# A change to a kernel

A Trainium2 kernel in raw Bass. Each change is traced through the code before it is run; then its result is given, and at the end why.

## The inputs

From the reference program:

~~~python
D_MODEL = 1024
BATCH = 1
SEQ = 512
DEPTH = 2
GRID_W = 64
CTX_LEN = 256
HEAD_DIM = 64
NORM_EPS = 1e-6
ROPE_BASE = 10000.0
POOL_WIDTH = 512
POOL_GROUPS = 4
POOL_WINDOWS = (2, 4, 8, 16)
POOL_GROUP_W = POOL_WIDTH // POOL_GROUPS
NA_HEADS = 8
NA_KH = 8
NA_KW = 16
NA_QC = 16
NA_KC = 32
SWA_HEADS = 8
SWA_KV_HEADS = 2
SWA_WINDOW = 128
SWA_BLOCK = 128
PEER_HEADS = 8
PEER_NKEYS = 128
PEER_EXPERTS = PEER_NKEYS * PEER_NKEYS
PEER_DKEY = 256
PEER_TOPK = 16
PEER_CHUNK = 128
NA_WIDTH = NA_HEADS * HEAD_DIM
SWA_Q_WIDTH = SWA_HEADS * HEAD_DIM
SWA_KV_WIDTH = SWA_KV_HEADS * HEAD_DIM
OFF_KN = 0
OFF_VN = OFF_KN + NA_WIDTH
OFF_KW = OFF_VN + NA_WIDTH
OFF_VW = OFF_KW + SWA_KV_WIDTH
CTX_KV_COLS = OFF_VW + SWA_KV_WIDTH
OFF_QN = CTX_KV_COLS
OFF_QW = OFF_QN + NA_WIDTH
OFF_A = OFF_QW + SWA_Q_WIDTH
OFF_G = OFF_A + POOL_WIDTH
IN_COLS = OFF_G + 3 * D_MODEL
kernel_name = 'hybrid_pool_natten_swa_peer_dit'
_drawn_inputs = setup_inputs
def setup_inputs(seed: int = 0) -> dict:
    key = jax.random.key(seed)
    ks = jax.random.split(key, 24)
    f32 = jnp.float32
    nrm = lambda k, shape, s: jax.random.normal(k, shape, f32) * s
    return {
        'x': nrm(ks[0], (BATCH, SEQ, D_MODEL), 1.0),
        'c': nrm(ks[1], (BATCH, D_MODEL), 1.0),
        'ctx': nrm(ks[2], (BATCH, CTX_LEN, D_MODEL), 1.0),
        'c_ctx': nrm(ks[3], (D_MODEL,), 1.0),
        'ada_w': nrm(ks[4], (DEPTH, D_MODEL, 6 * D_MODEL), D_MODEL ** -0.5),
        'ada_b': nrm(ks[5], (DEPTH, 6 * D_MODEL), 0.02),
        'norm1_g': 1.0 + nrm(ks[6], (DEPTH, D_MODEL), 0.02),
        'norm2_g': 1.0 + nrm(ks[7], (DEPTH, D_MODEL), 0.02),
        'w_in': nrm(ks[8], (DEPTH, D_MODEL, IN_COLS), D_MODEL ** -0.5),
        'pool_w': nrm(ks[9], (DEPTH, POOL_GROUPS, POOL_GROUP_W, POOL_GROUP_W), POOL_GROUP_W ** -0.5),
        'pool_scale': 1.0 + nrm(ks[10], (DEPTH, POOL_WIDTH), 0.1),
        'na_rpb': nrm(ks[11], (DEPTH, NA_HEADS, 2 * NA_KH - 1, 2 * NA_KW - 1), 0.1),
        'swa_sink': nrm(ks[12], (DEPTH, SWA_HEADS), 0.5),
        'w_branch_a': nrm(ks[13], (DEPTH, POOL_WIDTH, D_MODEL), POOL_WIDTH ** -0.5),
        'w_branch_b': nrm(ks[14], (DEPTH, NA_WIDTH, D_MODEL), NA_WIDTH ** -0.5),
        'w_branch_c': nrm(ks[15], (DEPTH, SWA_Q_WIDTH, D_MODEL), SWA_Q_WIDTH ** -0.5),
        'w_out': nrm(ks[16], (DEPTH, D_MODEL, D_MODEL), D_MODEL ** -0.5),
        'peer_wq': nrm(ks[17], (DEPTH, D_MODEL, PEER_HEADS * PEER_DKEY), D_MODEL ** -0.5),
        'peer_keys': nrm(ks[18], (DEPTH, PEER_HEADS, 2, PEER_NKEYS, PEER_DKEY // 2), (PEER_DKEY // 2) ** -0.5),
        'peer_u': nrm(ks[19], (DEPTH, PEER_EXPERTS, D_MODEL), D_MODEL ** -0.5),
        'peer_v': nrm(ks[20], (DEPTH, PEER_EXPERTS, D_MODEL), 0.5),
        'final_g': 1.0 + nrm(ks[21], (D_MODEL,), 0.02),
    }
def setup_inputs(seed=0):
    import zlib
    import numpy as np
    out = dict(_drawn_inputs(seed))
    spreads = {}
    factors = {'swa_sink': 8.0, 'final_g': 7.55, 'na_rpb': 2.688}
    for name, (base, spread) in spreads.items():
        noise = np.random.default_rng([zlib.crc32(name.encode()), seed]).standard_normal(out[name].shape)
        drawn = base * np.exp(spread * noise) if base else spread * noise
        out[name] = __import__('jax').numpy.asarray(drawn.astype(out[name].dtype))
    for name, factor in factors.items():
        out[name] = (out[name] * factor).astype(out[name].dtype)
    return out
~~~

## The kernel

This version passes the check below. Parts that the changes do not touch are left out, as marked.

~~~python
from contextlib import ExitStack, contextmanager
import concourse.bass as bass
from concourse import mybir
F32 = mybir.dt.float32
U32 = mybir.dt.uint32
ALU = mybir.AluOpType
ACT = mybir.ActivationFunctionType
AX = mybir.AxisListType
P = 128
D = 1024
KB = D // P
DEPTH = 2
SEQ, CTX = 512, 256
TOK = SEQ + CTX
LT, CT = SEQ // P, CTX // P
NT = LT + CT
GRID_W, QC, KC = 64, 16, 32
ROWS = SEQ // GRID_W
NCB = GRID_W // QC
HD = 64
PAIRS = 4
TW = 48
MODS = 6 * D
MCH = MODS // 512
AR = 4
POOLS = (2, 4, 8, 16)
PADL = 8
PADW = PADL + SEQ + PADL + PADL + CTX + PADL
HEADS, TOPK, NKEYS = 8, 16, 128
RING = 8
ITS = HEADS
SCALE = HD ** -0.5
EPS = 1e-6
LOW = -3.0e38
MASKED = -1.0e30
DB = KB // 2
def live_tiles(l):
    return NT if l < DEPTH - 1 else LT
def token_groups(l):
    return [(0, SEQ), (SEQ, CTX)] if l < DEPTH - 1 else [(0, SEQ)]
def key_start(n):
    return min(max(n * QC - 8, 0), GRID_W - KC)
class Steps:
    def __init__(self, eng, sem):
        self.eng, self.sem, self.n, self.at = eng, sem, 0, 0
    def done(self, instruction, held=None):
        instruction.then_inc(self.sem, 1)
        self.n += 1
        self.eng.wait_ge(self.sem, self.at + self.n)
        if held:
            self.eng.sem_inc(held, 1)
    @contextmanager
    def loop(self, count, per):
        first, outer = self.n, self.at
        with self.eng.Fori(0, count) as i:
            self.at = outer + i * per
            yield i
            assert self.n - first == per, f"the loop takes {self.n - first} steps"
        self.at = outer
        self.n = first + count * per
def build(nc, t):
    with ExitStack() as ctx:
        sb = lambda name, shape, dt=F32: ctx.enter_context(nc.sbuf_tensor(name, shape, dt))
        sem = lambda name: ctx.enter_context(nc.semaphore(name))
        per_layer = lambda name: [sem(f"{name}{l}") for l in range(DEPTH)]
        X = sb("X", [P, NT, D])
        H = sb("H", [P, NT, D])
        arena = sb("arena", [P, 33280])
# ... lines 69 to 81 left out
        PS = ctx.enter_context(nc.psum_tensor("PS", [P, 8, 512], F32))
        PSF = PS[:].rearrange("p b n -> p (b n)")
        def view(at, *dims):
            n = 1
            for d in dims:
                n *= d
            v = arena[:, at:at + n]
            if len(dims) == 2:
                return v.rearrange("p (a b) -> p a b", b=dims[1])
            if len(dims) == 3:
                return v.rearrange("p (a b c) -> p a b c", b=dims[1], c=dims[2])
            return v
        hT = view(27136, KB, TOK)
        qwT = view(0, PAIRS, TOK)
        kwT = view(3072, 2, TOK)
        Vw = view(4608, NT, P)
        VN = view(5376, 10, 512)
        oT = [view(10496 + 3072 * b, PAIRS, TOK) for b in range(3)]
        w_tok = view(10496, 10240)
        vn_st = view(20736, 2, 512)
        kdup = view(21760, 2, 2 * P)
        q_rot = view(22272, 2, 512)
        r_tmp = view(23296, 512)
        k_rot = view(23808, P)
        wqk = view(19712, 2, KB, P)
        k_st = view(21760, TOK)
        q_st = view(22528, TOK)
        prob = view(23296, 2, 640)
        probT = view(24576, 2, 5 * P)
        v_st = view(25856, 10, P)
        vw_st = view(5376, NT, P)
        q_2nd = view(26112, TOK)
        rpbT = H[:].rearrange("p a b -> p (a b)")[:, 0:8 * ROWS * TW].rearrange(
            "p (h r w) -> p h r w", h=8, r=ROWS)
# ... lines 116 to 132 left out
        U = view(12544, RING, D)
        V = view(12544 + RING * D, RING, D)
# ... lines 135 to 178 left out
        s_wqk = sem("s_wqk")
        a_z, a_zc, a_sk = sem("a_z"), sem("a_zc"), sem("a_sk")
        a_s, a_nm, a_p, a_n, a_t, a_pt, a_v, a_o, a_oc = [
            sem(x) for x in ("a_s", "a_nm", "a_p", "a_n", "a_t", "a_pt", "a_v", "a_o", "a_oc")]
# ... lines 183 to 196 left out
        def before(l, per):
            return sum(per(m) for m in range(l))
        NORM_TILES = [n for l in range(DEPTH) for n in (NT, live_tiles(l))] + [LT]
        HT_TILES = NORM_TILES[:-1] + [0]
# ... lines 201 to 210 left out
        NA, SWA = 0, 1
# ... lines 212 to 225 left out
        UN = [len(units(l, NA)) for l in range(DEPTH)]
        ZN = [4, 3]
        def unit_base(l, kind):
            return 2 + sum(2 * PAIRS * UN[m] for m in range(l)) + kind * PAIRS * UN[l]
        def z_base(l):
            return 1 + sum(PAIRS * ZN[m] for m in range(l))
        def q_tokens(kind, what, n):
            if what == "ctx":
                return lambda ap: ap[:, SEQ + n * P:SEQ + (n + 1) * P]
            if kind == SWA:
                return lambda ap: ap[:, n * P:(n + 1) * P]
            return lambda ap: ap[:, 0:SEQ].rearrange("p (r c) -> p r c", c=GRID_W)[:, :, n * QC:(n + 1) * QC]
        def flow(l, kind):
            return [(pp, x) for pp in range(1 + kind) for x in units(l, kind)]
        def bodies(eng, kind, body):
            if kind == SWA:
                with eng.Fori(0, 2) as g:
                    body(g * 2, g, False)
            else:
                with eng.Fori(0, PAIRS - 1) as p:
                    body(p, None, True)
                body(PAIRS - 1, None, False)
        def rounds(eng, l, body, steps=None, per=0):
            n = HEADS * live_tiles(l)
            body(0, 0, True, False)
            with (steps.loop((n - 2) // 2, 2 * per) if steps else eng.Fori(0, (n - 2) // 2)) as i:
                body(i * 2 + 1, 1, False, False)
                body(i * 2 + 2, 0, False, False)
            body(n - 1, 1, False, True)
        block = ctx.enter_context(nc.Block())
        @block.sync
        def _(sp):
# ... lines 258 to 263 left out
            for dst, name in ((ident, "ident"), (rope_cos, "rope_cos"), (rope_sin, "rope_sin"),
                              (na_mask, "na_mask"), (swa_mask, "swa_mask"), (iota, "iota"), (csil, "cc")):
                sp.dma_start(dst[:], t[name]).then_inc(s_const, 16)
            sp.dma_start(X[:, 0:LT, :], t["x"][0].rearrange("(t p) d -> p t d", p=P)).then_inc(s_x, 16)
            sp.dma_start(X[:, LT:NT, :], t["ctx"][0].rearrange("(t p) d -> p t d", p=P)).then_inc(s_x, 16)
# ... lines 269 to 276 left out
            def rows(l, which, parts, signal):
                for v in range(2):
                    for part in parts:
                        dst = gt[:, v] if part == 2 else modb[:, 2 * v + part]
                        for a in range(2):
                            row = t["mods_d"][l * MCH + 2 * (3 * which + part) + a, v:v + 1, :]
                            sp.dma_start(dst[:, a * 512:(a + 1) * 512], row.to_broadcast([P, 512])).then_inc(signal, 16)
            def shifts_scales(i):
                rows(i // 2, i % 2, (0, 1), n_in[i])
            def gate_rows(i):
                rows(i // 2, i % 2, (2,), s_gt)
            for r in range(AR):
                sp.wait_ge(s_mst[r], 1 + 16 * DEPTH * MCH // AR)
            shifts_scales(0)
            for l in range(DEPTH):
                if l:
                    sp.wait_ge(f_acc, 2 + it_base[l])
                sp.dma_start(sinks[:], t["sink"][l:l + 1, :].to_broadcast([P, 8])).then_inc(s_sink[l], 16)
                o = 0
                for c, n in enumerate((512, 256, 512)):
                    sp.dma_start(w_tok[:, o:o + KB * n], t["w_tok"][l, :, o:o + KB * n]).then_inc(s_wt[l][c], 16)
                    o += KB * n
                gate_rows(2 * l)
                for i in range(NT):
                    sp.wait_ge(s_vst, l * NT + i + 1)
                    sp.dma_start(t["vn_d"][l, i * P:(i + 1) * P, :], vn_st[:, i % 2, :]).then_inc(s_vout[i % 2], 16)
                for r in range(2):
                    sp.wait_ge(s_vout[r], 16 * (l + 1) * NT // 2)
                grid = t["vn_d"][l, 0:SEQ, :].rearrange("(r c) d -> r c d", c=GRID_W)
                for n in range(NCB):
                    for half in range(2):
                        for r in range(4):
                            sp.dma_start(VN[r * KC:(r + 1) * KC, 2 * n + half, :],
                                         grid[4 * half + r, key_start(n):key_start(n) + KC, :]).then_inc(s_vn[l], 16)
                for i in range(CT):
                    sp.dma_start(VN[:, 8 + i, :], t["vn_d"][l, SEQ + i * P:SEQ + (i + 1) * P, :]).then_inc(s_vn[l], 16)
                sp.wait_ge(n_t, c_base[2 * l + 1])
                sp.dma_start(rpbT, t["rpb"][l]).then_inc(s_rpb[l], 16)
                sp.wait_ge(s_tz[0], (l + 1) * NT)
                sp.wait_ge(s_tz[1], (l + 1) * NT)
                sp.wait_ge(s_tz[2], q_base[l + 1])
                with sp.Fori(0, PAIRS) as p:
                    sp.wait_ge(a_z, z_base(l) + p * ZN[l])
                    sp.dma_start(wqk, t["wqk"][p + l * PAIRS]).then_inc(s_wqk, 16)
                shifts_scales(2 * l + 1)
                sp.wait_ge(a_oc, unit_base(l, SWA))
                sp.dma_start(wpool, t["pool_w"][l]).then_inc(p_in, 16)
                sp.dma_start(pscale, t["pool_scale"][l]).then_inc(p_in, 16)
                for g in range(PAIRS):
                    if g >= 2:
                        sp.wait_ge(p_z, l * PAIRS + g - 1)
                    sp.dma_start(wa[:, g % 2], t["wa"][l, g]).then_inc(p_w[g % 2], 16)
                    if g:
# ... lines 330 to 361 left out
        def _(pe):
            pe.wait_ge(s_silu, 1)
            with pe.Fori(0, DEPTH * MCH // AR) as i:
                for r in range(AR):
                    pe.wait_ge(s_ada[r], 32 * i + 32)
                    pe.wait_ge(s_mod, AR * i + max(1, r - 2))
                    for k in range(KB):
                        mm = pe.matmul(PS[0:2, r, :], csil[:, k, :], ada[r][:, k, :], start=k == 0, stop=k == KB - 1)
                    mm.then_inc(s_mz, 1)
            def norm(i, tiles):
                for k in range(tiles):
                    pe.wait_ge(n_h, n_base[i] + k + 1)
                    for half in range(2):
                        x = 2 * k + half
                        if x >= 4:
                            pe.wait_ge(n_c, c_base[i] + x - 3)
                        for b in range(4):
                            mm = pe.transpose(PS[:, x % 4, b * P:(b + 1) * P],
                                              H[:, k, (4 * half + b) * P:(4 * half + b + 1) * P], ident[:])
                        mm.then_inc(n_t, 1)
            def tokens(l):
                nt = live_tiles(l)
                pe.wait_ge(n_c, c_base[2 * l + 1])
                def turn(k):
                    pe.wait_ge(s_kd, l * NT + k + 1)
                    if k:
                        pe.wait_ge(s_bc, bt_base[l] + k + min(k, nt))
                    for g in range(2):
                        mm = pe.transpose(PS[:, 6, g * P:(g + 1) * P], kdup[:, k % 2, g * P:(g + 1) * P], ident[:])
                    mm.then_inc(s_bt, 1)
                    if k < nt:
                        pe.wait_ge(s_qd, q_base[l] + k + 1)
                        for b in range(PAIRS):
                            mm = pe.transpose(PS[:, 7, b * P:(b + 1) * P], q_rot[:, k % 2, b * P:(b + 1) * P], ident[:])
                        mm.then_inc(s_bt, 1)
                for k in range(NT):
                    o = 0
                    for c, n in enumerate((512, 256, 512)):
# ... lines 400 to 412 left out
                        for kb in range(KB):
                            mm = pe.matmul(PS[:, 3 * (k % 2) + c, 0:n], hT[:, kb, k * P:(k + 1) * P], w[:, kb, :],
                                           start=kb == 0, stop=kb == KB - 1)
                        mm.then_inc(s_tz[c], 1)
                    if k:
                        turn(k - 1)
                turn(NT - 1)
                pe.wait_ge(s_vst, (l + 1) * NT)
                pe.wait_ge(s_bc, bt_base[l + 1])
            def attention(l, kind):
                todo = flow(l, kind)
                U = len(todo)
                def z(p, bank):
                    side, (t0, n) = 1 - bank // 2, ((0, SEQ), (SEQ, CTX))[bank % 2]
                    if bank == 0:
                        pe.wait_ge(s_wqk, p * 16 + 16 * (l * PAIRS + 1))
                    for k in range(KB):
                        mm = pe.matmul(PS[:, bank, 0:n], wqk[:, side, k, :], hT[:, k, t0:t0 + n],
                                       start=k == 0, stop=k == KB - 1)
                    mm.then_inc(a_z, 1)
                def body(p, g, more):
                    if kind == NA:
                        pe.wait_ge(a_zc, p * ZN[l] + (z_base(l) + ZN[l]))
                    else:
                        pe.wait_ge(a_sk, g * 3 + 3 * (2 * l + 1))
                    ub = p * UN[l] + unit_base(l, kind)
                    for u in range(U + 3 + more):
                        if u < U:
                            pp, (what, hh, n, s0) = todo[u]
                            ks, qs = k_st[hh * HD:(hh + 1) * HD], (q_st, q_2nd)[pp][hh * HD:(hh + 1) * HD]
                            at = 1024 * (u % 2)
                            lhs = qs[:, (SEQ if what == "ctx" else 0) + n * P:(SEQ if what == "ctx" else 0) + (n + 1) * P]
                            if u >= 2:
                                pe.wait_ge(a_p, ub + (u - 1))
                            if what == "lat":
                                if kind == NA:
                                    rhs = ks[:, 0:SEQ].rearrange("p (r c) -> p r c", c=GRID_W)[
                                        :, :, key_start(n):key_start(n) + KC]
                                else:
                                    rhs = ks[:, max(n - 1, 0) * P:min(n + 2, LT) * P]
                                pe.matmul(PSF[:, at + s0:at + 512], lhs, rhs, start=True, stop=True)
                            pe.matmul(PSF[:, at + 512:at + 768], lhs, ks[:, SEQ:TOK], start=True, stop=True).then_inc(a_s, 1)
                        w = u - 3
                        if 0 <= w < U:
                            pp, (what, hh, n, s0) = todo[w]
                            blocks = (768 - s0) // P
                            pe.wait_ge(a_pt, ub + (w + 1))
                            pe.wait_ge(a_oc, ub + (w - 1))
                            if w == 0:
                                pe.wait_ge(a_v, (g if kind == SWA else p) + (6 * l + 4 * kind + 1))
                            for b in range(5 - blocks, 5):
                                if kind == NA:
                                    v = v_st[:, (8 + b - 3) if b >= 3 else 2 * n + (b - 1), :]
                                else:
                                    v = vw_st[:, LT + b - 3 if b >= 3 else max(n - 1, 0) + b - (5 - blocks), :]
                                mm = pe.matmul(PS[:, 6 + w % 2, 0:P], v, probT[:, w % 2, b * P:(b + 1) * P],
                                               start=b == 5 - blocks, stop=b == 4)
                            mm.then_inc(a_o, 1)
                        w = u - 2
                        if 0 <= w < U:
                            blocks = (768 - todo[w][1][3]) // P
                            pe.wait_ge(a_n, ub + (w + 1))
                            pe.wait_ge(a_pt, ub + w)
                            for b in range(5 - blocks, 5):
                                mm = pe.transpose(PSF[:, 2048 + b * P:2048 + (b + 1) * P],
                                                  prob[:, w % 2, b * P:(b + 1) * P], ident[:])
                            mm.then_inc(a_t, 1)
                        if more and U <= u < U + ZN[l]:
                            z(p + 1, u - U)
                if kind == NA:
                    for bank in range(ZN[l]):
                        z(0, bank)
                bodies(pe, kind, body)
            def pool(l):
                groups = token_groups(l)
                ng = len(groups)
                def mix(g):
                    pe.wait_ge(p_pool, l * PAIRS + g + 1)
                    if g == 0:
                        pe.wait_ge(p_in, 32 * (l + 1))
                    else:
                        pe.wait_ge(p_ya, py_base[l] + ng * g)
                    for i, (t0, n) in enumerate(groups):
                        pe.matmul(PS[:, 4 + i, 0:n], wpool[:, g, :], pooled[:, t0:t0 + n], start=True, stop=True).then_inc(p_y, 1)
                for g in range(PAIRS):
                    pe.wait_ge(p_w[g % 2], 16 * (2 * l + g // 2 + 1))
                    if g >= 2:
                        pe.wait_ge(p_c, l * PAIRS + g - 1)
                    for i, (t0, n) in enumerate(groups):
                        for k in range(KB):
                            mm = pe.matmul(PS[:, 2 * (g % 2) + i, 0:n], wa[:, g % 2, k, :], hT[:, k, t0:t0 + n],
                                           start=k == 0, stop=k == KB - 1)
                    mm.then_inc(p_z, 1)
                    if g:
                        mix(g - 1)
                mix(PAIRS - 1)
                pe.wait_ge(p_ya, py_base[l + 1])
            def merge(l):
                groups = token_groups(l)
                base = 3 * KB * l
                with pe.Fori(0, KB // 2) as i:
                    for r in range(2):
                        pe.wait_ge(m_w[r], 16 * i + 16 * (l * KB // 2 + 1))
                        for b in range(3):
                            e = 3 * r + b
                            pe.wait_ge(m_m, 6 * i + (base + e + 1))
                            for s, (t0, n) in enumerate(groups):
                                for k in range(KB):
                                    mm = pe.matmul(PS[:, 4 * (e % 2) + s, 0:n], wgb[r][:, b * KB + k, :], hT[:, k, t0:t0 + n],
                                                   start=k == 0, stop=k == KB - 1)
                            mm.then_inc(m_z, 1)
                            for s, (t0, n) in enumerate(groups):
                                for k in range(PAIRS):
                                    mm = pe.matmul(PS[:, 4 * (e % 2) + 2 + s, 0:n], wgb[r][:, 3 * KB + b * PAIRS + k, :],
                                                   oT[b][:, k, t0:t0 + n], start=k == 0, stop=k == PAIRS - 1)
                            mm.then_inc(m_y, 1)
            def out_projection(l):
                pe.wait_ge(m_m, 2 + 3 * KB * (l + 1))
                nt = live_tiles(l)
                for x in range(2 * nt):
# ... lines 533 to 537 left out
                    for kb in range(KB):
                        mm = pe.matmul(PS[:, x % 4, :], mT[:, kb, k * P:(k + 1) * P], (wout_l, wout_r)[half][kb // DB][:, kb % DB, :],
                                       start=kb == 0, stop=kb == KB - 1)
                    mm.then_inc(g_z, 1)
            def queries(l):
                groups, nt = token_groups(l), live_tiles(l)
# ... lines 544 to 546 left out
                with pe.Fori(0, HEADS) as i:
                    for r in range(2):
                        pe.wait_ge(q_w[r], 16 * i + 16 * (l * HEADS + 1))
                        for s, (t0, n) in enumerate(groups):
                            for k in range(KB):
                                mm = pe.matmul(PS[:, 4 * r + s, 0:n], wqs[:, r, k, :], hT[:, k, t0:t0 + n],
                                               start=k == 0, stop=k == KB - 1)
                            mm.then_inc(q_z, 1)
                        pe.wait_ge(q_sc, 2 * i + (2 * HEADS * l + r + 1))
                        for k in range(nt):
                            if k % LT == 0:
                                pe.wait_ge(q_c, 2 * ng * i + (qz_base[l] + r * ng + k // LT + 1))
                            mm = pe.matmul(PSF[:, 2048 * r + 1024 + k * P:2048 * r + 1024 + (k + 1) * P],
                                           qb[:, r, k * P:(k + 1) * P], wqs[:, r, KB, :], start=True, stop=True)
                        mm.then_inc(q_s, 1)
            def experts(l):
                pe.wait_ge(q_sc, 2 + 2 * HEADS * (l + 1))
                with pe.Fori(0, live_tiles(l)) as k:
                    with pe.Fori(0, HEADS // 2) as hp:
                        for e in range(2):
                            it = k * HEADS + hp * 2 + (it_base[l] + e)
                            pe.wait_ge(f_acc, it + 1)
                            for s in range(TOPK):
                                pe.wait_ge(f_dg, it * TOPK + (s + 1))
                                pe.wait_ge(g_v[s % RING], it * 32 + 16 * (s // RING + 1))
                                for half in range(2):
                                    mm = pe.matmul(PS[:, 2 * e + half, :], diag[:, s % 4, :],
                                                   V[:, s % RING, half * 512:(half + 1) * 512],
                                                   start=s == 0, stop=s == TOPK - 1)
                                mm.then_inc(v_free, 1)
            for l in range(DEPTH):
                norm(2 * l, NT)
# ... lines 579 to 588 left out
        def _(act):
# ... lines 590 to 596 left out
            def norm(i, tiles):
                act.wait_ge(n_ss, i + 1)
                act.activation(ss[:, 2, :], ss[:, 1, :], ACT.Sqrt).then_inc(n_sq, 1)
                for x in range(2 * tiles):
                    k, half = x // 2, x % 2
                    act.wait_ge(n_t, c_base[i] + x + 1)
                    act.activation(hT[:, 4 * half:4 * half + 4, k * P:(k + 1) * P],
                                   PS[:, x % 4, :].rearrange("p (b n) -> p b n", n=P), ACT.Copy).then_inc(n_c, 1)
            def tokens(l):
                nt = live_tiles(l)
                def turn(k):
                    cols = slice(k * P, (k + 1) * P)
                    act.wait_ge(s_bt, bt_base[l] + k + min(k, nt) + 1)
                    act.activation(kwT[:, :, cols], PS[:, 6, 0:2 * P].rearrange("p (g n) -> p g n", n=P), ACT.Copy).then_inc(s_bc, 1)
                    if k < nt:
                        act.wait_ge(s_bt, bt_base[l] + k + min(k, nt) + 2)
                        act.activation(qwT[:, :, cols], PS[:, 7, :].rearrange("p (g n) -> p g n", n=P), ACT.Copy).then_inc(s_bc, 1)
                for k in range(NT):
                    act.wait_ge(s_tz[0], l * NT + k + 1)
                    done = l * NT // 2 + k // 2
                    if k >= 2:
                        act.wait_ge(s_vout[k % 2], 16 * done)
                    act.activation(vn_st[:, k % 2, :], PS[:, 3 * (k % 2), :], ACT.Copy).then_inc(s_vst, 1)
                    if k:
                        turn(k - 1)
                turn(NT - 1)
            def attention(l, kind):
                todo = flow(l, kind)
                U = len(todo)
                nq = SEQ if ZN[l] == 3 else TOK
                if kind == NA:
                    act.wait_ge(s_tz[2], q_base[l + 1])
                    act.wait_ge(s_bt, bt_base[l + 1])
                def copy(p, bank):
                    dst, (t0, n) = (k_st, q_st)[bank // 2], ((0, SEQ), (SEQ, CTX))[bank % 2]
                    act.wait_ge(a_z, p * ZN[l] + (z_base(l) + bank + 1))
                    out, src = dst[:, t0:t0 + n], PS[:, bank, 0:n]
                    if bank == 2:
                        out = out.rearrange("p (n r c) -> p n r c", r=ROWS, c=QC)
                        src = src.rearrange("p (r n c) -> p n r c", n=NCB, c=QC)
                    act.activation(out, src, ACT.Copy).then_inc(a_zc, 1)
                def body(p, g, more):
                    if kind == SWA:
                        act.activation(k_st, kwT[:, g, :], ACT.Copy).then_inc(a_sk, 1)
                        for pp, q in enumerate((q_st, q_2nd)):
                            act.activation(q[:, 0:nq], qwT[:, p + pp, 0:nq], ACT.Copy).then_inc(a_sk, 1)
                    ub = p * UN[l] + unit_base(l, kind)
                    for u in range(U + 3 + 2 * more):
                        w = u - 3
                        if 0 <= w < U:
                            pp, (what, hh, n, s0) = todo[w]
                            half = slice(hh * HD, (hh + 1) * HD)
                            act.wait_ge(a_o, ub + (w + 1))
                            src = PS[half, 6 + w % 2, 0:P]
                            dst = q_tokens(kind, what, n)(oT[1 + kind][half, p + pp, :])
                            if what == "lat" and kind == NA:
                                src = src.rearrange("p (r c) -> p r c", c=QC)
                            act.activation(dst, src, ACT.Copy).then_inc(a_oc, 1)
                        w = u - 2
                        if 0 <= w < U:
                            lo = todo[w][1][3] - P
                            act.wait_ge(a_t, ub + (w + 1))
                            if w >= 2:
                                act.wait_ge(a_o, ub + (w - 1))
                            act.activation(probT[:, w % 2, lo:640], PSF[:, 2048 + lo:2048 + 640], ACT.Copy).then_inc(a_pt, 1)
                        if u < U:
                            pp, (what, hh, n, s0) = todo[u]
                            c = att[:, u % 8, :]
                            at = 1024 * (u % 2)
                            act.wait_ge(a_nm, ub + (u + 1))
                            if u >= 2:
                                act.wait_ge(a_t, ub + (u - 1))
                            ins = act.activation(prob[:, u % 2, s0 - P:640], PSF[:, at + s0:at + 768], ACT.Exp,
                                                 bias=c[:, 1:2], scale=SCALE, accum_out=c[:, 2:3])
                            if kind == SWA:
                                ins = act.activation(c[:, 3:4], sink_st[:, 2 * pp + hh:2 * pp + hh + 1], ACT.Exp, bias=c[:, 1:2])
                            ins.then_inc(a_p, 1)
                        if u == 1:
                            act.wait_ge(a_o, ub)
                            if kind == NA:
                                act.activation(v_st, VN[:, :, bass.ds(p * P, P)], ACT.Copy).then_inc(a_v, 1)
                            else:
                                act.activation(vw_st[:, :, 0:HD], Vw[:, :, bass.ds(g * HD, HD)], ACT.Copy)
                                act.activation(vw_st[:, :, HD:P], Vw[:, :, bass.ds(g * HD, HD)], ACT.Copy).then_inc(a_v, 1)
                        if more and U < u <= U + ZN[l]:
                            copy(p + 1, u - U - 1)
                if kind == NA:
                    for bank in range(ZN[l]):
                        copy(0, bank)
                    act.wait_ge(s_vn[l], 16 * (8 * 4 + CT))
                bodies(act, kind, body)
            def pool(l):
                groups = token_groups(l)
                ng = len(groups)
                def mix(g):
                    for i, (t0, n) in enumerate(groups):
                        act.wait_ge(p_y, py_base[l] + ng * g + i + 1)
                        act.activation(oT[0][:, g, t0:t0 + n], PS[:, 4 + i, 0:n], ACT.Copy, scale=pscale[:, g:g + 1]).then_inc(p_ya, 1)
                act.wait_ge(p_pad, l + 1)
                act.wait_ge(p_in, 32 * (l + 1))
                for g in range(PAIRS):
                    act.wait_ge(p_z, l * PAIRS + g + 1)
                    if g:
                        act.wait_ge(p_pool, l * PAIRS + g)
                    for i, (t0, n) in enumerate(groups):
                        o = PADL if i == 0 else 3 * PADL + SEQ
                        ins = act.activation(a_pad[:, o:o + n], PS[:, 2 * (g % 2) + i, 0:n], ACT.Copy)
                    ins.then_inc(p_c, 1)
                    if g:
                        mix(g - 1)
                mix(PAIRS - 1)
            def merge(l):
                n = live_tiles(l) * P
                base = 3 * KB * l
                with act.Fori(0, KB // 2) as i:
                    for e in range(6):
                        act.wait_ge(m_z, 6 * i + (base + e + 1))
                        act.wait_ge(m_m, 6 * i + (base + e + 1))
                        act.activation(sig[:, e % 2, 0:n], PSF[:, 2048 * (e % 2):2048 * (e % 2) + n], ACT.Sigmoid).then_inc(m_sig, 1)
            def queries(l):
                groups = token_groups(l)
                ng = len(groups)
                with act.Fori(0, HEADS) as i:
                    for r in range(2):
                        for s, (t0, n) in enumerate(groups):
                            act.wait_ge(q_z, 2 * ng * i + (qz_base[l] + r * ng + s + 1))
                            if s == 0:
                                act.wait_ge(q_sc, 2 * i + (2 * HEADS * l + r + 1))
                            act.activation(qb[:, r, t0:t0 + n], PS[:, 4 * r + s, 0:n], ACT.Copy).then_inc(q_c, 1)
            def experts(l):
                act.wait_ge(q_s, 2 * HEADS * (l + 1))
                def exps(n, e):
                    act.wait_ge(f_nm, n + (it_base[l] + 1))
                    act.activation(top_ex[:, e, :], best[:], ACT.Exp, bias=red[:, 0:1],
                                   accum_out=red[:, 1 + 2 * e:2 + 2 * e]).then_inc(f_ex, 1)
                def diagonals(n, e, slots):
                    act.wait_ge(f_w, n + (it_base[l] + 1))
                    for s in slots:
                        act.wait_ge(v_free, n * TOPK + (it_base[l] * TOPK + RING + s - 3))
                        act.activation(diag[:, s % 4, :], ident[:], ACT.Copy, scale=wgt[:, e, s:s + 1]).then_inc(f_dg, 1)
                def body(n, e, first, last):
                    if not first:
                        diagonals(n - 1, 1 - e, range(0, TOPK // 2))
                    if not last:
                        exps(n + 1, 1 - e)
                    if not first:
                        diagonals(n - 1, 1 - e, range(TOPK // 2, TOPK))
                    act.wait_ge(u_free, n * TOPK + (it_base[l] * TOPK + RING + TOPK))
                    act.activation(act_out[:, e, :], act_in[:, e, :], ACT.Gelu).then_inc(f_gel, 1)
# ... lines 746 to 761 left out
        def _(dve):
            step = Steps(dve, s_dve)
            def square(k):
                step.done(dve.tensor_tensor_reduce(H[:, k, :], X[:, k, :], X[:, k, :], 1.0, 0.0, ALU.mult, ALU.add, ss[:, 0, k:k + 1]))
# ... lines 766 to 784 left out
            def rstd(i):
                dve.tensor_scalar(ss[:, 1, :], ss[:, 0, :], 1.0 / D, EPS, ALU.mult, ALU.add).then_inc(n_ss, 1)
                dve.wait_ge(n_sq, i + 1)
                step.done(dve.reciprocal(ss[:, 0, :], ss[:, 2, :]))
            def norm(l, which, tiles):
                i = 2 * l + which
                rstd(i)
                dve.wait_ge(n_in[i], 16 * 8)
                for k in range(tiles):
                    v = 0 if k < LT else 1
                    step.done(dve.scalar_tensor_tensor(H[:, k, :], X[:, k, :], ss[:, 0, k:k + 1], modb[:, 2 * v + 1, :], ALU.mult, ALU.mult))
                    dve.tensor_tensor(H[:, k, :], H[:, k, :], modb[:, 2 * v, :], ALU.add).then_inc(n_h, 1)
            def rotate(dst, src, nh, k):
                heads = lambda ap: ap.rearrange("p (h d) -> p h d", d=HD)
                wide = lambda ap: ap.rearrange("p (h a s f) -> p h a s f", a=2, s=2, f=16)
                step.done(dve.tensor_tensor(heads(dst), heads(src), rope_cos[:, k, :].unsqueeze(1).to_broadcast([P, nh, HD]), ALU.mult))
                tmp = r_tmp[:, 0:nh * HD]
                sin = rope_sin[:, k, :].rearrange("p (a s f) -> p a s f", s=2, f=16)
                for s in range(2):
                    step.done(dve.tensor_tensor(wide(tmp)[:, :, :, s, :], wide(src)[:, :, :, 1 - s, :],
                                                sin[:, :, s, :].unsqueeze(1).to_broadcast([P, nh, 2, 16]), ALU.mult))
                return dve.tensor_tensor(dst, dst, tmp, ALU.add)
# ... lines 807 to 850 left out
            def attention(l, kind):
                todo = flow(l, kind)
                U = len(todo)
                lat = 2 * NCB
                per = 2 * lat + 2 * U if kind == NA else 2 * 4 * (NCB - 1) + 4 * U + 1
                if kind == NA:
                    dve.wait_ge(s_rpb[l], 16)
                else:
                    dve.wait_ge(s_sink[l], 16)
                with step.loop(2 if kind == SWA else PAIRS, per) as g:
                    p = g * 2 if kind == SWA else g
                    ub = p * UN[l] + unit_base(l, kind)
                    if kind == SWA:
                        step.done(dve.tensor_copy(sink_st[:], sinks[:, bass.ds(p * 2, 4)]))
                    for u in range(U + 1):
                        if u < U:
                            pp, (what, hh, n, s0) = todo[u]
                            at = 1024 * (u % 2)
                            c = att[:, u % 8, :]
                            dve.wait_ge(a_s, ub + (u + 1))
                            softmax_bias(kind, todo, u, p * 2 + hh)
                            step.done(dve.tensor_reduce(c[:, 0:1], PSF[:, at + s0:at + 768], AX.X, ALU.max))
                            if kind == SWA:
                                step.done(dve.tensor_scalar(c[:, 0:1], c[:, 0:1], SCALE, sink_st[:, 2 * pp + hh:2 * pp + hh + 1], ALU.mult, ALU.max))
                                dve.tensor_scalar(c[:, 1:2], c[:, 0:1], -1.0, None, ALU.mult).then_inc(a_nm, 1)
                            else:
                                dve.tensor_scalar(c[:, 1:2], c[:, 0:1], -SCALE, None, ALU.mult).then_inc(a_nm, 1)
                        w = u - 1
                        if 0 <= w < U:
                            c = att[:, w % 8, :]
                            dve.wait_ge(a_p, ub + (w + 1))
                            if kind == SWA:
                                step.done(dve.tensor_tensor(c[:, 2:3], c[:, 2:3], c[:, 3:4], ALU.add))
                            step.done(dve.reciprocal(c[:, 0:1], c[:, 2:3]))
                            part = prob[:, w % 2, todo[w][1][3] - P:640]
                            dve.tensor_scalar(part, part, c[:, 0:1], None, ALU.mult).then_inc(a_n, 1)
            def pool(l):
                groups = token_groups(l)
                dve.wait_ge(a_o, unit_base(l, SWA) + PAIRS * UN[l])
                dve.memset(a_pad, 0.0).then_inc(p_pad, 1)
                for g, w in enumerate(POOLS):
                    dve.wait_ge(p_c, l * PAIRS + g + 1)
                    dve.wait_ge(p_inv, 16 * (l * PAIRS + g + 1))
                    if g:
                        dve.wait_ge(p_y, py_base[l] + len(groups) * g)
                    src, length, have = a_pad, PADW, 1
                    while have < w:
                        dst = win[:, have.bit_length() % 2, :]
                        length -= have
                        step.done(dve.tensor_tensor(dst[:, 0:length], src[:, 0:length], src[:, have:have + length], ALU.add))
                        src, have = dst, 2 * have
                    for i, (t0, n) in enumerate(groups):
                        o = PADL if i == 0 else 3 * PADL + SEQ
                        step.done(dve.tensor_tensor(pooled[:, t0:t0 + n], src[:, o - w // 2:o - w // 2 + n], inv_n[:, t0:t0 + n], ALU.mult))
                        ins = dve.tensor_tensor(pooled[:, t0:t0 + n], pooled[:, t0:t0 + n], a_pad[:, o:o + n], ALU.subtract)
                    ins.then_inc(p_pool, 1)
# ... lines 907 to 940 left out
            def queries(l):
                nt = live_tiles(l)
                table = S_all[:, 0:NT * 2 * HEADS * P].rearrange("p (k b n) -> p k b n", k=NT, n=P)
                with dve.Fori(0, HEADS) as i:
                    for r in range(2):
                        dve.wait_ge(q_s, 2 * i + (2 * HEADS * l + r + 1))
                        dve.tensor_copy(table[:, 0:nt, 2 * i + r, :],
                                        PSF[:, 2048 * r + 1024:2048 * r + 1024 + nt * P].rearrange("p (k n) -> p k n", n=P)).then_inc(q_sc, 1)
                dve.wait_ge(q_sc, 2 + 2 * HEADS * (l + 1))
            def top16(values, indices, rows, cut):
                step.done(dve.max(values[:, 0:8], rows), s_held)
                dve.max_index(indices[:, 0:8], values[:, 0:8], rows)
                step.done(dve.match_replace(cut, values[:, 0:8], rows, LOW), s_held)
                step.done(dve.max(values[:, 8:16], cut), s_held)
                return dve.max_index(indices[:, 8:16], values[:, 8:16], cut)
# ... lines 956 to 981 left out
                def products(n, e, slots):
                    for s in slots:
                        dve.wait_ge(g_u[s % RING], n * 32 + (base * 32 + 16 * (s // RING + 1)))
                        row = U[:, s % RING, :]
                        dve.tensor_tensor_reduce(row, row, h_st, 1.0, 0.0, ALU.mult, ALU.add,
                                                 act_in[:, e, s:s + 1]).then_inc(u_free, 1)
                def update(n, e):
                    tile = n // HEADS
                    v = 0 if l == DEPTH - 1 else tile // LT
                    row = X[:, tile, :]
                    dve.wait_ge(v_free, n * TOPK + (base * TOPK + RING + TOPK))
                    dve.tensor_tensor(x_upd, PSF[:, 1024 * e:1024 * (e + 1)], gt[:, v, :], ALU.mult).then_inc(f_acc, 1)
                    dve.wait_ge(f_acc, n + (base + 3))
                    step.done(dve.tensor_tensor(row, row, x_upd, ALU.add))
                def body(n, e, first, last):
                    step.done(dve.tensor_copy(h_st, H[:, n // HEADS, :]))
                    dve.tensor_copy(expert_v[:, e, :], expert_u[:, e, :]).then_inc(f_vidx, 1)
                    products(n, e, range(0, 4))
                    if not last:
                        route(n + 1, 1 - e, l)
                    products(n, e, range(4, TOPK))
                    dve.wait_ge(f_ex, n + (base + 1))
                    step.done(dve.reciprocal(red[:, 2:3], red[:, 1 + 2 * e:2 + 2 * e]))
                    step.done(dve.tensor_scalar(gate[:, e, :], top_ex[:, e, :], red[:, 2:3], None, ALU.mult))
                    dve.wait_ge(f_gel, n + (base + 1))
                    dve.tensor_tensor(wgt[:, e, :], gate[:, e, :], act_out[:, e, :], ALU.mult).then_inc(f_w, 1)
                    if not first:
                        update(n - 1, 1 - e)
# ... lines 1010 to 1036 left out
                def gather(ring, table, places, free, landed, n, s):
                    pool.wait_ge(free, n * TOPK + (base * TOPK + s + 1))
                    if not isinstance(n, int):
                        pool.sem_inc(s_held, 1)
                    pool.indirect_dma_start(ring[:, s % RING, :], None, table, bass.IndirectOffsetOnAxis(
                        ap=places[:, s:s + 1], axis=0)).then_inc(landed[s % RING], 16)
                def body(n, e, first, last):
                    pool.wait_ge(f_idx, n + (base + 1))
                    if not first:
                        pool.wait_ge(f_vidx, n + base)
                    for s in range(TOPK):
                        gather(U, t["peer_u"][l], expert_u[:, e, :], u_free, g_u, n, s)
                        if not first:
                            gather(V, t["peer_v"][l], expert_v[:, 1 - e, :], v_free, g_v, n - 1, s)
# ... lines 1051 to 1055 left out
def constants(np):
# ... lines 1057 to 1071 left out
        for t0, n in ((0, SEQ), (SEQ, CTX)):
            x = np.arange(n)
            inv_n[g, t0:t0 + n] = 1.0 / (np.clip(x - w // 2 + w, 0, n) - np.clip(x - w // 2, 0, n))
    return {
# ... lines 1076 to 1078 left out
        "iota": np.tile(np.arange(TOPK, dtype=np.float32), (P, 1)),
# ... lines 1080 to 1124 left out
def kernel(**inputs):
# ... lines 1126 to 1130 left out
    t = {k: nc.dram_tensor("in_" + k, a.shape, mybir.dt.from_np(a.dtype), kind="ExternalInput").ap() for k, a in arrays.items()}
    t["mods_d"] = nc.dram_tensor("mods_d", (DEPTH * MCH, 2, 512), F32).ap()
    t["vn_d"] = nc.dram_tensor("vn_d", (DEPTH, TOK, 512), F32).ap()
    t["out"] = nc.dram_tensor("out_0", (1, SEQ, D), F32, kind="ExternalOutput").ap()
# ... lines 1135 to 1140 left out
~~~

## The check

Each version is built for the chip and then run in the instruction-level simulator with its race detector on. The run must end, and the outputs must be finite and agree with the reference within bounds. A version can fail by a data race, a semaphore race, a deadlock, NaN or inf, wrong values, a read of memory that it has not written, or a refusal by the build. The simulator fills memory that was never written with NaN and refuses most reads of bytes that still belong to an earlier tile.

## Change 1, to the kernel above

~~~diff
--- before.py
+++ after.py
@@ -103,6 +103,7 @@
         q_rot = view(22272, 2, 512)
         r_tmp = view(23296, 512)
         k_rot = view(23808, P)
+        wqk_first = view(24576, 2, KB, P)
         wqk = view(19712, 2, KB, P)
         k_st = view(21760, TOK)
         q_st = view(22528, TOK)
@@ -296,6 +297,7 @@
                 for c, n in enumerate((512, 256, 512)):
                     sp.dma_start(w_tok[:, o:o + KB * n], t["w_tok"][l, :, o:o + KB * n]).then_inc(s_wt[l][c], 16)
                     o += KB * n
+                sp.dma_start(wqk_first, t["wqk"][l * PAIRS]).then_inc(s_wqk, 16)
                 gate_rows(2 * l)
                 for i in range(NT):
                     sp.wait_ge(s_vst, l * NT + i + 1)
@@ -315,9 +317,10 @@
                 sp.wait_ge(s_tz[0], (l + 1) * NT)
                 sp.wait_ge(s_tz[1], (l + 1) * NT)
                 sp.wait_ge(s_tz[2], q_base[l + 1])
-                with sp.Fori(0, PAIRS) as p:
-                    sp.wait_ge(a_z, z_base(l) + p * ZN[l])
-                    sp.dma_start(wqk, t["wqk"][p + l * PAIRS]).then_inc(s_wqk, 16)
+                sp.dma_start(wqk[:, 0], t["wqk"][l * PAIRS, :, 0]).then_inc(s_wqk, 16)
+                with sp.Fori(0, PAIRS - 1) as p:
+                    sp.wait_ge(a_z, z_base(l) + ZN[l] + p * ZN[l])
+                    sp.dma_start(wqk, t["wqk"][p + (l * PAIRS + 1)]).then_inc(s_wqk, 16)
                 shifts_scales(2 * l + 1)
                 sp.wait_ge(a_oc, unit_base(l, SWA))
                 sp.dma_start(wpool, t["pool_w"][l]).then_inc(p_in, 16)
@@ -422,21 +425,19 @@
             def attention(l, kind):
                 todo = flow(l, kind)
                 U = len(todo)
-                def z(p, bank):
-                    side, (t0, n) = 1 - bank // 2, ((0, SEQ), (SEQ, CTX))[bank % 2]
-                    if bank == 0:
-                        pe.wait_ge(s_wqk, p * 16 + 16 * (l * PAIRS + 1))
+                def z(w, p, x, bank):
+                    side, (t0, n) = (0, 1, 1, 0)[x], ((0, SEQ), (SEQ, CTX))[x // 2]
                     for k in range(KB):
-                        mm = pe.matmul(PS[:, bank, 0:n], wqk[:, side, k, :], hT[:, k, t0:t0 + n],
+                        mm = pe.matmul(PS[:, bank, 0:n], w[:, side, k, :], hT[:, k, t0:t0 + n],
                                        start=k == 0, stop=k == KB - 1)
                     mm.then_inc(a_z, 1)
                 def body(p, g, more):
                     if kind == NA:
-                        pe.wait_ge(a_zc, p * ZN[l] + (z_base(l) + ZN[l]))
+                        pe.wait_ge(a_zc, p * ZN[l] + (z_base(l) + 3))
                     else:
                         pe.wait_ge(a_sk, g * 3 + 3 * (2 * l + 1))
                     ub = p * UN[l] + unit_base(l, kind)
-                    for u in range(U + 3 + more):
+                    for u in range(U + 3):
                         if u < U:
                             pp, (what, hh, n, s0) = todo[u]
                             ks, qs = k_st[hh * HD:(hh + 1) * HD], (q_st, q_2nd)[pp][hh * HD:(hh + 1) * HD]
@@ -452,8 +453,14 @@
                                     rhs = ks[:, max(n - 1, 0) * P:min(n + 2, LT) * P]
                                 pe.matmul(PSF[:, at + s0:at + 512], lhs, rhs, start=True, stop=True)
                             pe.matmul(PSF[:, at + 512:at + 768], lhs, ks[:, SEQ:TOK], start=True, stop=True).then_inc(a_s, 1)
+                        if u == 1 and kind == NA and ZN[l] == 4:
+                            pe.wait_ge(s_wqk, p * 16 + 16 * ((PAIRS + 1) * l + 2))
+                            pe.wait_ge(a_oc, ub)
+                            z(wqk, p, 3, 7)
                         w = u - 3
                         if 0 <= w < U:
+                            if w == 1 and kind == NA and ZN[l] == 4:
+                                pe.wait_ge(a_zc, p * ZN[l] + (z_base(l) + 4))
                             pp, (what, hh, n, s0) = todo[w]
                             blocks = (768 - s0) // P
                             pe.wait_ge(a_pt, ub + (w + 1))
@@ -477,11 +484,14 @@
                                 mm = pe.transpose(PSF[:, 2048 + b * P:2048 + (b + 1) * P],
                                                   prob[:, w % 2, b * P:(b + 1) * P], ident[:])
                             mm.then_inc(a_t, 1)
-                        if more and U <= u < U + ZN[l]:
-                            z(p + 1, u - U)
+                        if more and u >= U:
+                            if u == U:
+                                pe.wait_ge(s_wqk, p * 16 + 16 * ((PAIRS + 1) * l + 3))
+                            z(wqk, p + 1, u - U, u - U)
                 if kind == NA:
-                    for bank in range(ZN[l]):
-                        z(0, bank)
+                    pe.wait_ge(s_wqk, 16 * ((PAIRS + 1) * l + 1))
+                    for x in range(3):
+                        z(wqk_first, 0, x, x)
                 bodies(pe, kind, body)
             def pool(l):
                 groups = token_groups(l)
@@ -627,11 +637,11 @@
                 if kind == NA:
                     act.wait_ge(s_tz[2], q_base[l + 1])
                     act.wait_ge(s_bt, bt_base[l + 1])
-                def copy(p, bank):
-                    dst, (t0, n) = (k_st, q_st)[bank // 2], ((0, SEQ), (SEQ, CTX))[bank % 2]
-                    act.wait_ge(a_z, p * ZN[l] + (z_base(l) + bank + 1))
+                def copy(p, x, bank):
+                    dst, (t0, n) = (q_st, k_st, k_st, q_st)[x], ((0, SEQ), (SEQ, CTX))[x // 2]
+                    act.wait_ge(a_z, p * ZN[l] + (z_base(l) + x + 1))
                     out, src = dst[:, t0:t0 + n], PS[:, bank, 0:n]
-                    if bank == 2:
+                    if x == 0:
                         out = out.rearrange("p (n r c) -> p n r c", r=ROWS, c=QC)
                         src = src.rearrange("p (r n c) -> p n r c", n=NCB, c=QC)
                     act.activation(out, src, ACT.Copy).then_inc(a_zc, 1)
@@ -641,7 +651,7 @@
                         for pp, q in enumerate((q_st, q_2nd)):
                             act.activation(q[:, 0:nq], qwT[:, p + pp, 0:nq], ACT.Copy).then_inc(a_sk, 1)
                     ub = p * UN[l] + unit_base(l, kind)
-                    for u in range(U + 3 + 2 * more):
+                    for u in range(U + 3 + more):
                         w = u - 3
                         if 0 <= w < U:
                             pp, (what, hh, n, s0) = todo[w]
@@ -671,6 +681,8 @@
                             if kind == SWA:
                                 ins = act.activation(c[:, 3:4], sink_st[:, 2 * pp + hh:2 * pp + hh + 1], ACT.Exp, bias=c[:, 1:2])
                             ins.then_inc(a_p, 1)
+                        if u == 1 and kind == NA and ZN[l] == 4:
+                            copy(p, 3, 7)
                         if u == 1:
                             act.wait_ge(a_o, ub)
                             if kind == NA:
@@ -678,11 +690,11 @@
                             else:
                                 act.activation(vw_st[:, :, 0:HD], Vw[:, :, bass.ds(g * HD, HD)], ACT.Copy)
                                 act.activation(vw_st[:, :, HD:P], Vw[:, :, bass.ds(g * HD, HD)], ACT.Copy).then_inc(a_v, 1)
-                        if more and U < u <= U + ZN[l]:
-                            copy(p + 1, u - U - 1)
+                        if more and u > U:
+                            copy(p + 1, u - U - 1, u - U - 1)
                 if kind == NA:
-                    for bank in range(ZN[l]):
-                        copy(0, bank)
+                    for x in range(3):
+                        copy(0, x, x)
                     act.wait_ge(s_vn[l], 16 * (8 * 4 + CT))
                 bodies(act, kind, body)
             def pool(l):
~~~

### Trace

1. Hunks in order:
- `wqk_first = view(24576, 2, KB, P)`: new arena name, 2048 columns, 24576 to 26624.
- sync: a DMA fills `wqk_first` after the `w_tok` loads, `s_wqk` +16.
- sync: the four-trip loop becomes `wqk[:, 0]` (+16), then three trips of full `wqk`, gated on `a_z`.
- PE: `z(w, p, x, bank)` reordered to q lat, k lat, k ctx, q ctx, with the old `s_wqk` wait removed; the entry wait is `a_zc` +3; the body range is U+3.
- PE: the fourth product goes to bank 7 at u == 1, with new waits on `s_wqk`, `a_oc` and `a_zc`.
- PE: products for the next pair at u = U to U+2; the first three products read `wqk_first`.
- ACT: `copy(p, x, bank)` matches; range U+3+more; copy 3 from bank 7 at u == 1.

2. Does `wqk_first` land on live bytes? In the token stage `w_tok` is 10496 to 20736, `vn_st` reaches 21760, `kdup` 22272, `q_rot` 23296, `r_tmp` 23808 and `k_rot` 23936, all below 24576. `hT` starts at 27136. In layer 1 it overlaps `V` (20736 to 28928). The SP first waits `f_acc` at 2 + it_base[1]. That last increment follows the `v_free` wait in `update`, so the PE has finished reading `V`. At layer 0 the SP has passed the `s_mst` waits. Some other views are left out. No overlap shows.

3. Who overwrites `wqk_first` afterwards? `probT` is 24576 to 25856, `v_st` starts at 25856. ACT writes both inside the body, after `copy(0, x, x)` has waited for all three `a_z` counts. Those increments come from the products that read `wqk_first`, so this order holds.

4. Do the reordered operands agree? x = 0: side 0, latent, `q_st`. x = 1: side 1, latent, `k_st`. x = 2: side 1, context, `k_st`. x = 3: side 0, context, `q_st`. The old code had side 1 for k and side 0 for q, and the rearrangement now sits on x == 0, latent q. The values agree.

5. Is bank 7 free at u == 1? The PE waits `a_oc` at ub, so every earlier output copy has finished. For pair 0, `unit_base(0, NA)` is 2, and the wait `ub + (w - 1)` at w = 1 is also ub, consistent with a counter offset by two. The next writer of bank 7 is w = 1 at u = 4, and it waits `a_zc` at z_base + 4p + 4. Bank 6 takes w = 0. ACT reaches copy 3 after its u = 1 Exp, which needs only scores already issued; the PE needs that copy at u = 4. No cycle appears. Context q is needed at u = 8 if units list the 8 latent ones first, as `lat = 2 * NCB` suggests; `units` is left out.

6. Do the next pair's products hit unread scores? At u = U the PE has waited `a_n` for unit U-2 before z on bank 0. At U+1 it waits for unit U-1, so bank 2 at U+2 is safe whichever half holds which unit. The next body's scores wait for three copies. ACT's range U+4 gives copies at u = U+1 to U+3, x = 0 to 2. Counts close.

7. `s_wqk` counts for layer 0: `wqk_first` takes it to 16, `wqk[:, 0]` to 32, the three trips to 48, 64, 80. Layer 1 begins at 80, matching `16 * ((PAIRS + 1) * l + 1)` = 96. Pair p's x = 3 waits 32 + 16p; the next pair waits 48 + 16p. Numerically right.

8. Can the first wait, `pe.wait_ge(s_wqk, 16 * ((PAIRS + 1) * l + 1))`, be met only by `wqk_first`? Between the issue of `wqk_first` and the issue of `wqk[:, 0]` the SP waits on `s_vst`, `s_vout`, `n_t` and `s_tz`. Those report norm transposes, token matmuls, copies and stores, and none of their producers waits on `s_wqk` on the printed lines. So `wqk[:, 0]` can be issued with `wqk_first` still in flight. The PE's wait at 16 is reached after `tokens`, at about the same point at which the `s_tz` waits let the SP proceed. The PE's wait is not a condition for that second issue.

9. Would the shared queue save it? The Trainium skill's DMA page says each transfer's 16 is up to sixteen separate engine increments, that completion is not FIFO per issuing engine, and that two DMAs in flight on one semaphore can fill each other's count. Eight engines of `wqk_first` and eight second-transfer increments also give 16, and the products then read `wqk_first` before it is complete. The HWDGE may also post 16 - k increments at once. The long token stage makes an early landing likely in time, but time is no order. The removed code had this protection: the loop waited `a_z` before each load, and that count followed the PE's wait for the earlier load. The new pair of loads has lost it.

10. Are the later loads ordered? In layer 0 trip 0 waits `a_z` at 1 + 4 = 5, which includes x = 3 of pair 0, itself after the wait for 32. That orders both first transfers before the next. In layer 1 `ZN` is 3, so x = 3 is absent and nobody waits for `wqk[:, 0]` before trip 0's load. Trip 0 waits z_base(1) + 3, met by products from `wqk_first` alone. The full `wqk` load can then write side 0 while the pair-0 load still writes it: an unordered double write, and another shared count. This comes later in the run.

11. The forecast ranks the layer 0 semaphore fault first: two transfers on `s_wqk` with a wait at the first one's 16 that the second can help meet. The layer 1 write-write race on `wqk` side 0 follows. Other changed accesses close. A semaphore race is expected; a data race is the runner-up, should the detector treat the shared queue differently.

Verdict before the run: it fails with a semaphore race (chance of passing: 8 in 100).

### Result

The version failed with a data race.

~~~text
RaceCondition: Single-core race (core 0)
WRITE(arena) without proper synchronization with prior op WRITE(arena) that updates s_wqk to 112, but this WRITE only waited on s_wqk >= 96. Both are SDMA packets (numbered per (queue, engine) ring, over the whole run, in the order their producers registered them): prior is packets on HWDGE queue of SP (qSPDynamicHW) engines 0,1,2,3,4,5,6,7,8,9,10,11,12,13,14,15 (#227 on engine 0); current is packets on HWDGE queue of SP (qSPDynamicHW) engines 0,1,2,3,4,5,6,7,8,9,10,11,12,13,14,15 (#228 on engine 0): same ring (engine 0), but no packet from #227 up to (not including) #228 carries DMB or WB, an [cut]
Prior Instruction I-412 :  SP DMACopy wait:S[s_tz2]>=10 out=[dt.float32@arena_set+19712:[[33280, 128], [1, 1024]]] in=[dt.float32@in_wqk_set+1048576:[[2048, 128], [1, 1024]]] queue=qSPDynamicHW mode=Copy oob_is_err=True cce_op=AluOpType.bypass single_packet=False ant_dge_precooked=True  update:S[s_wqk]+=16
Current Instruction I-429 :  SP DMACopy out=[dt.float32@arena_set+19712:[[33280, 128], [1, 2048]], R64[SP_bcreg0_lo:SP_bcreg0_hi]] in=[dt.float32@in_wqk_set:R[SP_tmp_427][[2048, 128], [1, 2048]], R64[SP_bcreg0_lo:SP_bcreg0_hi]] queue=qSPDynamicHW mode=Copy oob_is_err=True cce_op=AluOpType.bypass single_packet=False ant_dge_precooked=True  update:S[s_wqk]+=16
~~~

## Trying a fix

Step 10 found it: I-412 loads `wqk[:, 0]` in layer 1 and brings `s_wqk` to 112; I-429, the loop's full load, is ordered only after 96. The SP must wait for 112 before the loop; this keeps every count.

~~~diff
--- before.py
+++ after.py
@@ -319,4 +319,5 @@
                 sp.wait_ge(s_tz[2], q_base[l + 1])
                 sp.dma_start(wqk[:, 0], t["wqk"][l * PAIRS, :, 0]).then_inc(s_wqk, 16)
+                sp.wait_ge(s_wqk, 16 * ((PAIRS + 1) * l + 2))
                 with sp.Fori(0, PAIRS - 1) as p:
                     sp.wait_ge(a_z, z_base(l) + ZN[l] + p * ZN[l])
~~~

The new wait is 32 in layer 0 and 112 in layer 1, both reached by loads already issued, so it adds no cycle. It orders both writes of `wqk` side 0. Step 9's shared count looks harmless: the `vn_d` stores follow `wqk_first` on the same rings, and the SP waits `s_vout` before `wqk[:, 0]`. A hidden fault later in layer 1 remains the main risk. Chance of passing: 88 in 100.

The patched version passed the check.

The pass confirms that the added wait ends the reported race in layer 1; the patched version was not run on a chip. The patch cures the fault: in layer 0 the wait for 32 asks nothing that the loop's `a_z` wait did not already imply. It keeps a layer 1 load that nothing reads. "The SP must wait for 112" is too strong: the PE could wait for 112 before its third layer 1 product, whose `a_z` count the SP awaits.

## Why change 1 failed

The rule that decides is in the message and on the Trainium skill's DMA page: sharing an engine or ring does not order two DMAs' writes; a completion wait does. Before the change, each `wqk` load followed an `a_z` count that came after the PE's wait for the load before it. A chip could be harmed too, since pair 0's weights landing last would leave wrong weights for pair 1; not run.

The trace in hindsight. Step 10 named the reported fault exactly; step 11 ranked it below a false one. Steps 8 and 9 held that `wqk[:, 0]` "can be issued with `wqk_first` still in flight". Step 8 listed `s_vout` but never tested what its completion implies. The `vn_d` stores follow `wqk_first` on the SP queue, and the SP waits `sp.wait_ge(s_vout[r], 16 * (l + 1) * NT // 2)` before `wqk[:, 0]`. Both transfers span 128 partitions, so k = 16, and the Trainium skill says an engine's semaphore increment lands only after every earlier write from that engine. The full `s_vout` counts therefore put `wqk_first` and its 16 increments first.

The patched version keeps that pair in both layers, with no new wait between the two loads. Step 10's "another shared count" is no second fault: the two loads do share `s_wqk`, but the next-pair wait at 128 needs `wqk_first`, I-412 and I-429 all complete.

To carry over. When a load gets a consumer only in some layers, check in each layer which wait orders it before the next write to its buffer. Before calling a shared DMA semaphore unordered, check whether a waited later DMA on the same queue and all the same engines already implies the earlier one has landed.
